# A change to a kernel

A Trainium2 kernel in raw Bass. Each change is traced through the code before it is run; then its result is given, and at the end why.

## The inputs

From the reference program:

~~~python
D_MODEL = 1024
BATCH = 1
SEQ = 1024
DEPTH = 2
QBLOCK = 128
WINDOW = 128
EPS = 1e-6
ROPE_THETA = 10000.0
MLA_HEADS = D_MODEL // 128
MLA_Q_RANK = D_MODEL // 4
MLA_KV_RANK = D_MODEL // 8
MLA_NOPE = 64
MLA_ROPE = 32
MLA_V = 64
SWA_HEADS = D_MODEL // 128
SWA_KV_HEADS = SWA_HEADS // 4
SWA_HEAD_DIM = 64
FOX_HEADS = D_MODEL // 64
FOX_HEAD_DIM = 64
FOX_WIDTH = FOX_HEADS * FOX_HEAD_DIM
FORGET_BIAS_INIT = 2.0
EVEN_WIDTH = MLA_HEADS * MLA_V + SWA_HEADS * SWA_HEAD_DIM
EVEN_SPLITS = (MLA_Q_RANK, MLA_KV_RANK, MLA_ROPE, SWA_HEADS * SWA_HEAD_DIM,
               SWA_KV_HEADS * SWA_HEAD_DIM, SWA_KV_HEADS * SWA_HEAD_DIM, EVEN_WIDTH)
ODD_SPLITS = (FOX_WIDTH, FOX_WIDTH, FOX_WIDTH, FOX_HEADS, FOX_WIDTH)
N_EVEN = (DEPTH + 1) // 2
N_ODD = DEPTH // 2
DEPTH_2 = 1
MIX_WIDTH = D_MODEL
MLSTM_WIDTH = D_MODEL // 2
MLSTM_HEADS = 4
MLSTM_HEAD_DIM = MLSTM_WIDTH // MLSTM_HEADS
CHUNK = 64
CONV_WIDTH = 4
POOL_WIDTH = MIX_WIDTH - MLSTM_WIDTH
MEM_LEN = 256
def setup_inputs(seed=0):
    out = dict(first_inputs(seed))
    for name, value in second_inputs(seed + 1).items():
        if name != "x":
            out[name + "_2"] = value
    return out
def setup_inputs(seed=0):
    import zlib
    import numpy as np
    out = dict(_drawn_inputs(seed))
    spreads = {}
    factors = {'e_g_in': 3.056,
     'e_g_q_a': 8.0,
     'e_g_kv_a': 8.0,
     'e_sinks': 36.514,
     'b_i_2': 64.0,
     'head_norm_g_2': 4.912,
     'router_bias_2': 2.912,
     'ln_moe_b_2': 2.853,
     'o_g_in': 8.0,
     'o_b_f': 5.364,
     'pool_scale_2': 3.677}
    for name, (base, spread) in spreads.items():
        noise = np.random.default_rng([zlib.crc32(name.encode()), seed]).standard_normal(out[name].shape)
        drawn = base * np.exp(spread * noise) if base else spread * noise
        out[name] = __import__('jax').numpy.asarray(drawn.astype(out[name].dtype))
    for name, factor in factors.items():
        out[name] = (out[name] * factor).astype(out[name].dtype)
    return out
~~~

## The kernel

This version passes the check below. Parts that the changes do not touch are left out, as marked.

~~~python
from contextlib import ExitStack
import concourse.bass as bass
from concourse import mybir
F32 = mybir.dt.float32
BF16 = mybir.dt.bfloat16
I32 = mybir.dt.int32
U32 = mybir.dt.uint32
ALU = mybir.AluOpType
ACT = mybir.ActivationFunctionType
AXX = mybir.AxisListType.X
MUL, ADD, SUB, MAX, MIN = ALU.mult, ALU.add, ALU.subtract, ALU.max, ALU.min
S = 1024
D = 1024
NT = 8
# ... lines 15 to 42 left out
KW = 256
class Event:
    def __init__(self, sem, base=0):
        self.sem, self.base, self.n = sem, base, 0
    def block(self, n):
        at = self.n
        self.n += n
        return at
    def again(self, n=0):
        at = self.block(n)
        return Event(self.sem, self.base + at)
class Waits:
    def __init__(self, eng):
        self.eng, self.seen, self.kept = eng, {}, {}
# ... lines 57 to 60 left out
    def wait_ge(self, event, value):
        if value > self.seen.get(id(event), 0):
            self.eng.wait_ge(event.sem, event.base + value)
            self.seen[id(event)] = value
class Chain:
    def __init__(self, eng, sem):
        self.eng, self.sem, self.n = eng, sem, 0
# ... lines 68 to 70 left out
    def done(self):
        self.eng.wait_ge(self.sem, self.n)
def program(nc, x, positions, e_g_in, e_w_in, e_g_q_a, e_w_q_up, e_g_kv_a, e_w_kv_up, e_sinks, e_w_out,
# ... lines 74 to 78 left out
    with ctx:
        def event(name):
            return Event(ctx.enter_context(nc.semaphore(name)))
        vec, act, pe, pool, sync = nc.vector, nc.scalar, nc.tensor, nc.gpsimd, nc.sync
        A = ctx.enter_context(nc.sbuf_tensor("arena", [128, 52920], F32))
# ... lines 84 to 101 left out
        HT = area(32 * KW).rearrange("p (k s) -> p k s", k=8)
        OT = area(32 * KW).rearrange("p (k s) -> p k s", k=8)
        WR = [area(16 * KW) for _ in range(4)]
        X0 = top[0]
        XB = [area(4 * KW) for _ in range(3)]
# ... lines 107 to 111 left out
        def scr(kb, words):
            return SCR[:, int(kb * KW):int(kb * KW) + words]
        def bank(b, n=1):
            return PS[:, 512 * b:512 * (b + n)]
        def cols(buf, t):
            return buf[:, :, 128 * t:128 * t + 128]
        def tiled(buf, k):
            return buf.rearrange("p (k c) -> p k c", k=k)
# ... lines 120 to 125 left out
        def mm(o, a, b, start, stop):
            return pe.matmul(o, a, b, start=start, stop=stop)
        def tr(o, a):
            return pe.transpose(o, a, ident)
        d_w = [event(f"weights_{i}_landed") for i in range(4)]
        w_at = {}
        def weights(name, slot, parts):
            d_w[slot].n += 16 * parts
            w_at[name] = (d_w[slot], d_w[slot].n)
            return WR[slot]
        def landed(eng, name):
            eng.wait_ge(*w_at[name])
        wA = tiled(weights("latents", 0, 1)[:, 0:8 * 416], 8)
        w1 = weights("up", 1, 3)
        wqk, wkv = tiled(w1[:, 0:1536], 2), w1[:, 1536:2560]
        w_g1 = tiled(weights("gates of mla", 2, 1), 8)
        VM = tiled(WR[3], 8)
        w_sq = tiled(weights("queries of swa", 0, 1), 8)
# ... lines 144 to 151 stand in the diff
        w_pmix = tiled(weights("pool mix", 2, 1)[:, 0:512], 4)
        w_o3 = [tiled(weights("out 3a", 3, 1), 8), tiled(weights("out 3b", 1, 1), 8)]
        wx = [tiled(weights(f"memory {j}", turns[j], 1), 8) for j in range(4)]
        wq = [tiled(weights(f"cross {j}", turns[j], 1), 8) for j in range(2)]
        w_o4 = [tiled(weights("out 4a", 3, 1), 8), tiled(weights("out 4b", 1, 1), 8)]
        wgu = [tiled(weights(f"expert {e}", turns[e % 4], 2), 8) for e in range(16)]
        c_v = event("vector_step")
        c_a = event("scalar_step")
        V = Waits(vec)
        C = Waits(act)
        P = Waits(pe)
        G = Waits(pool)
        Y = Waits(sync)
        vs = Chain(vec, c_v.sem)
        cs = Chain(act, c_a.sem)
        gs = Chain(pool, event("pool_step").sem)
# ... lines 168 to 170 left out
        proj_done, res_done = event("projected"), event("added")
# ... lines 172 to 178 left out
        def over(*events):
            return [(e, e.n) for e in events]
        def meet(eng, stage):
            for e, n in stage:
                eng.wait_ge(e, n)
# ... lines 184 to 187 left out
        def load_k(dst, src, event):
            sync.dma_start(dst, src.rearrange("(k p) c -> p k c", p=128)).then_inc(event.sem, 16)
# ... lines 190 to 204 left out
        lat_proj, lat_sq, lat_eps, lat_root = event("latents_projected"), event("latents_squared"), event("latents_variance"), event("latents_root")
        lat_normed, lat_turned, lat_out = event("latents_normed"), event("latents_turned"), event("latents_out")
# ... lines 207 to 215 left out
        def sp_entry():
# ... lines 217 to 228 left out
            for t in range(3, NT):
# ... lines 230 to 233 left out
                if t == 4:
                    for a in range(2):
                        sync.dma_start(wkv[:, 512 * a:512 * a + 512].rearrange("p (h c) -> p h c", h=8),
                                       up[a]).then_inc(d_w[1].sem, 16)
# ... lines 238 to 483 left out
        p_turned, pt_a, pt_v = event("weights_turned"), event("turned_weights_by_act"), event("turned_weights_by_dve")
# ... lines 485 to 804 left out
        def pe_swa():
# ... lines 806 to 809 left out
            for s in range(32 + 3):
                if s < 32:
                    p, t = s // 8, s % 8
                    lo = 128 if t == 0 else 0
# ... lines 814 to 821 left out
                if s >= 5 and s % 4 == 1:
# ... lines 823 to 826 left out
                    for i in range(4 * g, 4 * g + 4):
                        t = i % 8
                        blocks = [1] if t == 0 else [0, 1]
# ... lines 830 to 857 left out
        def act_swa():
# ... lines 859 to 861 left out
            for s in range(32 + 3):
                if s < 32:
                    lo = 128 if s % 8 == 0 else 0
# ... lines 865 to 872 left out
                if 1 <= s <= 32:
                    i = s - 1
                    lo = 128 if i % 8 == 0 else 0
# ... lines 876 to 888 left out
        def dve_swa():
            meet(V, mla_over)
            for s in range(32 + 4):
                if s < 32:
                    p, t = s // 8, s % 8
                    lo = 128 if t == 0 else 0
# ... lines 895 to 957 left out
        def pe_out(st, w, names, before, more=None, ahead=None, made=0):
            meet(P, before)
            for n in names:
                landed(P, n)
            for i in range(NT + 2):
                if i < made:
                    pass
                elif i < NT:
                    sb = bank(2 * (i % 2), 2)
                    P.wait_ge(res_done, st.res + i - 1)
                    for n in range(2):
                        for k in range(NK):
                            m = mm(sb[:, 512 * n:512 * n + 512], OT[:, k, 128 * i:128 * i + 128], w[n][:, k, :], k == 0, k == 7)
                    m.then_inc(proj_done.sem, 1)
                elif i == NT and ahead is not None:
                    ahead()
                if 1 <= i <= NT:
                    P.wait_ge(xn_done, st.xn + i)
                    P.wait_ge(ht_a, st.a + i - 1)
                    P.wait_ge(ht_v, st.v + i - 1)
                    turn_tile(XN[(i - 1) % 2], x_turned)
                if i >= 2 and more is not None:
                    P.wait_ge(ht_a, st.a + i - 1)
                    P.wait_ge(ht_v, st.v + i - 1)
                    more(i - 2)
        def act_turned(st, t):
            C.wait_ge(x_turned, st.turn + 2 * t + 1)
            act.activation(HT[:, 0:4, 128 * t:128 * t + 128], tiled(bank(4), 4), ACT.Copy).then_inc(ht_a.sem, 1)
        def dve_turned(st, t):
            V.wait_ge(x_turned, st.turn + 2 * t + 2)
            vec.tensor_copy(HT[:, 4:8, 128 * t:128 * t + 128], tiled(bank(5), 4)).then_inc(ht_v.sem, 1)
# ... lines 989 to 995 left out
        def act_out_rms(st, before, stored, made=0):
# ... lines 997 to 1002 left out
        def dve_out_sum(st, i, xb):
            buf = XB[i % 3]
            V.wait_ge(proj_done, st.proj + i + 1)
# ... lines 1006 to 1014 left out
        def dve_out_rms(st, before, xb, gains, made=0):
# ... lines 1016 to 1023 left out
        def pool_rms(st):
            for i in range(NT):
                s = ent[i % 3]
                G.wait_ge(eps_done, st.eps + i + 1)
                root(s[:, 2:3], s[:, 1:2]).then_inc(pow_done.sem, 1)
        GN_O = scr(16, 1024)
        out1 = Step(True)
# ... lines 1031 to 1033 left out
        out1_over = over(res_done, xn_done, ht_a, ht_v, x_turned, proj_done)
        def sp_out1():
# ... lines 1036 to 1039 left out
            for t in range(NT):
                Y.wait_ge(res_done, out1.res + t + 1)
                sync.dma_start(x1[128 * t:128 * t + 128, :], XB[t % 3]).then_inc(d_sx[t % 3].sem, 16)
                if t + 3 < NT:
                    Y.wait_ge(xn_done, out1.xn + t + 1)
                    Y.wait_ge(d_sx[t % 3], s_out1[t % 3] + 16 * (t // 3 + 1))
                    load_tile(x[0], t + 3, out1)
        def stored_all(eng):
            for d, n in x1_stored:
                eng.wait_ge(d, n)
        x1_stored = over(*d_sx)
        QF = [scr(8 * i, 1024) for i in range(2)]
# ... lines 1052 to 1063 stand in the diff
        bfc = stats(1)
        d_wf, d_bf = event("forget_weights_landed"), event("forget_bias_landed")
        wf_zero = event("gate_weights_zeroed")
        d_aug = [event(f"decay_rows_landed_{i}") for i in range(4)]
# ... lines 1068 to 1074 stand in the diff
        gates_done = sw_gr.again()
        FOX_STEPS = 16
        fox_kind, fox_place = {}, {}
        def fox_ring(key, eng):
            fox_place[key] = len(fox_place)
            fox_kind[key] = (eng, len([k for k in fox_kind if fox_kind[k][0] == eng]))
        def fox_units(u):
            p, g = u // 2, u % 2
            if g == 0:
                return [("v", p, 0), ("v", p, 1), ("g", p, 0), ("g", p, 1)]
# ... lines 1085 to 1119 stand in the diff
            return [(b, 1, 128 * b) for b in range(4)]
# ... lines 1121 to 1152 stand in the diff
            for k in range(NK):
                m = mm(bank(6 + n)[0:16, :], WF[:, k, 0:16], HT[:, k, 512 * n:512 * n + 512], k == 0, k == 7)
            m.then_inc(ff_proj.sem, 1)
        def pe_fox_ahead():
            P.wait_ge(ht_a, out1.a + 4)
# ... lines 1158 to 1205 stand in the diff
                mm(sb[:, lo:512], KF[p % 2][64 * h:64 * h + 64, 128 * b:128 * b + 128],
                   QF[p % 2][64 * h:64 * h + 64, 512 * g + lo:512 * g + 512], True, True).then_inc(ring_made.sem, 1)
        def pe_fox_values(u):
# ... lines 1209 to 1233 stand in the diff
                    m = tr(bank(4 + half)[:, 128 * j:128 * j + 128], VT[:, 128 * t:128 * t + 128])
                m.then_inc(vt_turned.sem, 1)
        def pe_fox_turn_largest(u):
            for h in range(2):
                P.wait_ge(kmax_done, 2 * u + h + 1)
                if u:
                    P.wait_ge(st_moved, fox_chunks_before(u - 1, h) + len(fox_chunks(u - 1)))
                else:
                    P.wait_ge(lc_out, 1)
                P.wait_ge((vt_a, vt_v)[h], (u + 1) // 2)
# ... lines 1244 to 1252 left out
        def pe_fox():
            meet(P, out1_over)
            pe_forget(1)
            for w, n in (("q", 0), ("k", 0), ("q", 1), ("k", 1)):
                pe_fox_unit((w, 0, n))
            P.wait_ge(decay_done, 2)
            for b in range(8):
# ... lines 1260 to 1296 stand in the diff
                    m.then_inc(proj_done.sem, 1)
        def act_fox_scores(u, blocks):
            p, g = u // 2, u % 2
            for b, h in blocks:
                if b < 4 * g:
# ... lines 1302 to 1314 stand in the diff
            C.wait_ge(ff_biased, 3)
            cs(act.activation(NLC[0:16, :], NLC[0:16, :], ACT.Exp, scale=-1.0))
            cs.done()
            act.activation(NLC[0:16, :], NLC[0:16, :], ACT.Ln, bias=1.0).then_inc(ff_exp.sem, 1)
            for w, n in (("q", 0), ("k", 0), ("q", 1), ("k", 1)):
# ... lines 1320 to 1341 stand in the diff
            p, g = u // 2, u % 2
            at = [0, 0]
            for b in range(4 * g + 4):
                lo = 128 * max(0, b - 4 * g)
                if b >= 4 * g:
                    for h in range(2):
                        key = ("s", u, b, h)
# ... lines 1349 to 1360 stand in the diff
                            at[h] = vs.n
# ... lines 1362 to 1368 stand in the diff
                    else:
                        m.then_inc(kmax_done.sem, 1)
        def dve_fox_move(u, h):
# ... lines 1372 to 1378 stand in the diff
            p, g = u // 2, u % 2
            if u < 15:
                fox_made(V, ("d", u))
# ... lines 1382 to 1388 stand in the diff
            V.wait_ge(gates_done, u + 1)
# ... lines 1390 to 1396 stand in the diff
            V.wait_ge(d_bf, 16)
            for n in range(2):
                V.wait_ge(ff_proj, n + 1)
                vec.tensor_scalar(LC[0:16, 512 * n:512 * n + 512], bank(6 + n)[0:16, :], bfc[0:16, :], None,
                                  ADD).then_inc(ff_biased.sem, 1)
            V.wait_ge(ff_biased, 2)
            lf, e, zz = LC[0:16, :], NLC[0:16, :], XB[2][0:16, :]
            vec.scalar_tensor_tensor(e, lf, -1.0, lf, MUL, MAX).then_inc(ff_biased.sem, 1)
# ... lines 1405 to 1408 left out
            vs(vec.scalar_tensor_tensor(lf, lf, 0.0, e, MIN, SUB))
# ... lines 1410 to 1412 left out
            V.wait_ge(decay_done, 1)
            vec.memset(ONEF, 1.0).then_inc(decay_done.sem, 1)
            V.wait_ge(lc_turned, 1)
            vec.tensor_scalar(XB[2][:, 0:128], bank(5)[:, 0:128], -1.0, None, MUL).then_inc(lc_out.sem, 1)
# ... lines 1417 to 1422 stand in the diff
                    vec.tensor_copy(VF[:, 4:8, :], tiled(bank(5), 4)).then_inc(vt_v.sem, 1)
                    for n in range(2):
                        dve_fox_gate(u // 2, n)
                if u:
                    dve_fox_out(u - 1)
                for h in range(2):
# ... lines 1429 to 1456 stand in the diff
                                m.then_inc(st_sum.sem, 1)
        out2 = Step(True)
        g_out2 = d_g.block(16)
        x_out2 = x_block()
        s_out2 = [d.block(16 * 4) for d in d_sn]
        x2_stored = over(*d_sn)
        out2_over = over(res_done, xn_done, ht_a, ht_v, x_turned, proj_done)
        def sp_out2():
            meet(Y, fox_over)
            load_tile(x1, 2, out2)
            sp_mixer_first()
            for t in range(NT):
                Y.wait_ge(xn_done, out2.xn + t + 1)
# ... lines 1470 to 1473 left out
        class Units:
# ... lines 1475 to 1482 left out
            def bank(self, key):
                return bank(6 + self.of[key][0] % 2)
# ... lines 1485 to 1495 left out
            def made(self, eng, key):
                eng.wait_ge(f_pe, self.p + self.of[key][0] + 1)
        XW = A[:, X0:X0 + 12 * KW]
        CV = [(OT[:, 4, :], OT[:, 5, :]), (scr(4.5, 1024), scr(8.5, 1024))]
# ... lines 1500 to 1510 left out
        NUM = [XW[:, 2080 + 160 * i:2240 + 160 * i] for i in range(5)]
# ... lines 1512 to 1516 left out
        PSC = stats(4)
# ... lines 1518 to 1554 left out
        def load_mix(h):
            for j in range(4):
                at = 512 * j + 128 * h
# ... lines 1558 to 1586 left out
        def pe_mix_qk(h, w, n):
            landed(P, f"mix {h}")
            zb = mix.free(("qk"[w], h, n))
# ... lines 1590 to 1592 left out
        def pe_mix_vo(h, t):
            zb = mix.free(("vo", h, t))
# ... lines 1595 to 1626 left out
        def act_mix_qk(h, w, n):
            zb = zb_of(h, w)
            C.wait_ge(conv_done, (w, 2 - 2 * w)[h] if h < 2 else 2 * h - 1 + w)
            mix.made(C, ("qk"[w], h, n))
            act.activation(zb[:, 3 + 512 * n:515 + 512 * n], mix.bank(("qk"[w], h, n)), ACT.Copy).then_inc(f_a.sem, 1)
        def act_mix_vo(h, t):
# ... lines 1633 to 1635 left out
            zb = mix.bank(("vo", h, t))
# ... lines 1637 to 1648 left out
        def dve_conv(h, w, taps):
# ... lines 1650 to 1652 left out
            cv, ch, zb = CV[h % 2][w], 4 * w + h, zb_of(h, w)
# ... lines 1654 to 1698 left out
        def pe_mixer_ahead():
# ... lines 1700 to 2008 left out
        def dve_out_ln(st, before, xb, gains, stored, per=16):
# ... lines 2010 to 2032 left out
        def act_out_ln(st, before, ahead=None):
# ... lines 2034 to 2305 left out
        TOK, GSL = rt(8), rt(32)
# ... lines 2307 to 2594 left out
        def act_moe():
# ... lines 2596 to 2599 left out
            for x in range(17):
# ... lines 2601 to 2606 left out
                for i in moe_downs(x):
# ... lines 2608 to 2611 left out
                    act.activation(YS[i % 3][:, 0:512], bank((2, 6)[i % 2]), ACT.Identity,
                                   scale=GSL[:, c:c + 1]).then_inc(ys_a.sem, 1)
# ... lines 2614 to 2649 left out
        HS = [scr(40 + 2 * i, 512) for i in range(2)]
# ... lines 2651 to 2692 left out
        def act_all():
            for i in range(128):
                C.wait_ge(fb_z, i + 1)
                C.wait_ge(fb_t, i - 1)
                act.activation(HS[i % 2][:, 256:512], bank(6 + i % 2)[:, 0:256], ACT.Exp, scale=-1.0).then_inc(fb_x.sem, 1)
                C.wait_ge(fb_t, i + 1)
                C.wait_ge(fb_y, i - 1)
                act.activation(HF[i % 2], bank(4 + i % 2)[:, 0:256], ACT.Copy).then_inc(fb_tc.sem, 1)
        def dve_all():
            V.wait_ge(d_put, 384)
            V.wait_ge(fb_x4, 16)
            for i in range(128):
                e, t = i // 8, i % 8
                hs, zb = HS[i % 2], bank(6 + i % 2)
# ... lines 2707 to 2713 left out
                vec.tensor_tensor(hs[:, 0:256], hs[:, 0:256], zb[:, 256:512], MUL).then_inc(fb_h.sem, 1)
                V.wait_ge(fb_y, i + 1)
                V.wait_ge(fb_add, i)
                vec.tensor_tensor(OT[:, t, :], OT[:, t, :], bank(2 * (i % 2), 2), ADD).then_inc(fb_add.sem, 1)
# ... lines 2718 to 2736 left out
        def pool_last():
            for t in range(NT):
                s = lnst[t % 3]
                G.wait_ge(eps_done, fin.eps + t + 1)
                root(s[:, 15:16], s[:, 14:15]).then_inc(pow_done.sem, 1)
        def act_last():
            for t in range(NT):
                s = lnst[t % 3]
                C.wait_ge(mean_scaled, t + 1)
                act.activation(OTf[t], OTf[t], ACT.Identity, scale=s[:, 15:16], bias=s[:, 16:17]).then_inc(last_norm.sem, 1)
        def dve_last_out(t):
            V.wait_ge(d_g, g_moe + 32)
            V.wait_ge(last_norm, t + 1)
            vec.tensor_tensor(OTf[t], OTf[t], XB[0], MUL).then_inc(last_gain.sem, 1)
            V.wait_ge(last_gain, t + 1)
            vec.tensor_tensor(OTf[t], OTf[t], XB[1], ADD).then_inc(xn_done.sem, 1)
# ... lines 2753 to 2774 left out
        def pe_program():
            pe_entry()
            pe_queries()
            pe_mla()
# ... lines 2779 to 2785 stand in the diff
            pe_out(out4, w_o4, ("out 4a", "out 4b"), cross_over, pe_route)
            pe_route_slots()
            pe_moe()
        def act_program():
# ... lines 2790 to 2793 left out
            act_out_rms(out1, swa_over, None)
# ... lines 2795 to 2830 left out
        for eng in (V, C, P, G, Y):
# ... lines 2832 to 2841 left out
        for eng in (V, C, P, G, Y):
# ... lines 2843 to 2890 left out
~~~

## The check

Each version is built for the chip and then run in the instruction-level simulator with its race detector on. The run must end, and the outputs must be finite and agree with the reference within bounds. A version can fail by a data race, a semaphore race, a deadlock, NaN or inf, wrong values, a read of memory that it has not written, or a refusal by the build. The simulator fills memory that was never written with NaN and refuses most reads of bytes that still belong to an earlier tile. The race detector takes semaphore waits and drains, with what follows from them, as order. Queue order serves between TensorE's matmuls and transposes, except in the row-tile case below; on another engine it does not order a compute instruction's write after an earlier compute instruction's read, whatever the distance. It also counts as data races, when nothing orders them, two engines on one PSUM bank and 32-partition quadrant, reads included; two matmuls from different row tiles of one tiling mode into one bank and quadrant; and two Pool instructions in which different Q7 cores both read or both write the same 16 partitions, the cores being counted from each operand's start partition. A wait on an engine's compute instruction covers its earlier compute instructions. Most reads of SBUF or PSUM bytes last written under another tensor's name are refused, padding included.

## Change 1, to the kernel above

~~~diff
--- before.py
+++ after.py
@@ -144,8 +144,13 @@
         w_skv = tiled(weights("keys of swa", 1, 1)[:, 0:2048], 8)
         w_g2 = tiled(weights("gates of swa", 2, 1), 8)
         w_o1 = [tiled(weights("out 1a", 3, 1), 8), tiled(weights("out 1b", 0, 1), 8)]
-        fw = [tiled(weights(f"fox {p}", (1, 3)[p % 2], 4), 8) for p in range(8)]
-        w_o2 = [tiled(weights("out 2a", 3, 1), 8), tiled(weights("out 2b", 1, 1), 8)]
+        for p in range(8):
+            weights(f"fox qk {p}", 2, 2)
+            weights(f"fox vg {p}", 1, 2)
+        fw = [[tiled(WR[1][:, 2048 * i:2048 * i + 2048], 8) for p in range(8)] for i in range(2)]
+        for name, slot in (("out 2b lower", 3), ("out 2b upper", 1), ("out 2a", 0)):
+            weights(name, slot, 1)
+        w_o2 = [tiled(WR[3], 8), tiled(WR[1], 8)]
         turns = (0, 2, 3, 1)
         mw = [tiled(weights(f"mix {h}", turns[h], 4), 8) for h in range(4)]
         w_pin = tiled(weights("pools", 0, 1), 8)
@@ -1052,12 +1057,15 @@
         KF = [scr(8 * i + 4, 1024) for i in range(2)]
         VT = scr(16, 1024)
         VF = tiled(scr(20, 1024), 8)
-        SX = [[tiled(scr(24 + 8 * h, 2048), 4) for h in range(2)], [tiled(WR[0], 8), tiled(WR[2], 8)]]
+        SXB = [[scr(24 + 5 * h, 1280) for h in range(2)], [WR[0], WR[2]]]
+        LEFT = [[scr(34 + 2 * i, 512) for i in range(3)], [scr(56, 512), WR[0][:, 3328:3840], WR[2][:, 3328:3840]]]
+        LEFT = [[tiled(e, 4) for e in s3] for s3 in LEFT]
+        RIGHT = [tiled(WR[3][:, 0:2048], 4), tiled(WR[3][:, 2048:4096], 4), tiled(A[:, X0:X0 + 2048], 4)]
         MR = [scr(40 + 2 * h, 512) for h in range(2)]
         SU = [scr(44 + 2 * h, 512) for h in range(2)]
         RC, MKT = scr(48, 512), scr(50, 512)
         GX = [scr(52 + 2 * n, 512) for n in range(2)]
-        LC, NLC = XB[0], XB[1]
+        LC, NLC = scr(24, 1024), scr(28, 1024)
         NLK = tiled(XB[2][:, 0:128], 8)
         ONEF = XB[2][:, 128:192]
         MX = XB[2][:, 192:200]
@@ -1068,7 +1076,9 @@
         ff_proj, ff_biased, ff_exp, decay_done = event("forget_projected"), event("forget_biased"), event("forget_exp"), event("decay_summed")
         lc_turned, lc_out = (e.again() for e in (q_proj, q_roped))
         ring_made, ring_a, ring_v = (e.again() for e in (s_done, ex_done, mx_done))
-        first_made, first_a = (e.again() for e in (p_turned, pt_a))
+        last_sums, tanh_done = p_turned.again(), pt_a.again()
+        quad_made, quad_a, quad_v = (e.again() for e in (lat_proj, lat_sq, lat_eps))
+        left_made, right_made = lat_root.again(), lat_normed.again()
         kmax_done, kmax_turned, m_known, m_spread = (e.again() for e in (sw_max, sw_turned, sw_added, ws_done))
         st_moved, st_exp, st_sum, st_pv, st_out = (e.again() for e in (pt_v, sw_exp, sw_out, pv_done, og_done))
         vt_turned, vt_a, vt_v = (e.again() for e in (q_turned, qt_a, qt_v))
@@ -1085,35 +1095,57 @@
             return [(w, p + 1, n) for n in range(2) for w in "qk"] if p < 7 else []
         def fox_blocks(u):
             return [(b, h) for b in range(4 * (u % 2) + 4) for h in range(2)]
+        def sx(g, h, b, lo, n=1):
+            if b < 4 * g:
+                return tiled(SXB[g][h][:, 512 * b:512 * (b + n)], n)[:, :, lo:512]
+            d = b - 4 * g
+            at = 2048 * g + 512 * d - 64 * d * (d - 1)
+            return tiled(SXB[g][h][:, at + lo - 128 * d:at + 512 - 128 * d], 1)
+        fox_order = {}
         for w in (("q", 0, 0), ("k", 0, 0), ("q", 0, 1), ("k", 0, 1)):
+            fox_order[w] = len(fox_order)
             fox_ring(w, "a")
         for u in range(FOX_STEPS):
             for b, h in fox_blocks(u):
+                fox_order[("s", u, b, h)] = len(fox_order)
                 fox_ring(("s", u, b, h), "a" if b < 4 * (u % 2) else "v")
             if u >= 1:
+                fox_order[("o", u - 1)] = len(fox_order)
+                fox_order[("d", u - 1)] = len(fox_order)
                 fox_ring(("d", u - 1), "v")
-            for unit in fox_units(u)[1:]:
-                fox_ring(unit, "a")
+        fox_order[("o", 15)] = 6
+        fox_keys = list(fox_order)
         def fox_bank(key):
-            return bank(fox_place[key] % 4)
+            return bank(6 if key == ("o", 15) else fox_order[key] % 4)
         def fox_made(eng, key):
             eng.wait_ge(ring_made, fox_place[key] + 1)
         def fox_emptied(eng, key):
+            if key[0] == "o":
+                eng.wait_ge(st_out, key[1] + 1)
+                return
             by, n = fox_kind[key]
             if by == "a":
                 eng.wait_ge(ring_a, n + 1)
             else:
                 eng.wait_ge(ring_v, n + 1)
-        fox_keys = list(fox_place)
         def fox_free(key):
-            n = fox_place[key]
+            n = fox_order[key]
             if n >= 4:
                 fox_emptied(P, fox_keys[n - 4])
             return fox_bank(key)
-        def fox_first(unit):
-            return unit[0] == "v" and unit[2] == 0 or unit[0] == "q" and unit[2] == 0 and unit[1] > 0
-        def fox_first_n(unit):
-            return 2 * unit[1] if unit[0] == "v" else 2 * unit[1] - 1
+        QUADS = 15
+        def quad_weights(n):
+            q = (n + 1) // 2
+            w = fw[1 - n % 2][q]
+            return ("fox qk" if n % 2 else "fox vg") + f" {q}", [[w[:, 4 * k:4 * k + 4, 128 * r:128 * r + 128] for k in range(2)]
+                                                               for r in range(2)]
+        def quad_places(n):
+            q = (n + 1) // 2
+            if n % 2:
+                return QF[q % 2][:, 0:512], QF[q % 2][:, 512:1024], KF[q % 2][:, 0:512], KF[q % 2][:, 512:1024], 0.125
+            return VT[:, 0:512], VT[:, 512:1024], OT[:, q, 0:512], OT[:, q, 512:1024], 0.5
+        def right_part(k, n):
+            return HT[:, 4 * k:4 * k + 4, 512 * n:512 * n + 512]
         def fox_chunks(u):
             if u % 2:
                 return [(0, 2, 0), (2, 2, 0), (4, 1, 0), (5, 1, 128), (6, 1, 256), (7, 1, 384)]
@@ -1121,32 +1153,33 @@
         def fox_chunks_before(u, h=0):
             return sum(2 * len(fox_chunks(v)) for v in range(u)) + h * len(fox_chunks(u))
         for e, n in ((ring_made, len(fox_place)), (ring_a, len([k for k in fox_kind if fox_kind[k][0] == "a"])),
-                     (ring_v, len([k for k in fox_kind if fox_kind[k][0] == "v"])), (first_made, 16), (first_a, 15),
+                     (ring_v, len([k for k in fox_kind if fox_kind[k][0] == "v"])), (last_sums, 1), (tanh_done, 16), (quad_made, 7 * QUADS), (quad_a, QUADS),
+                     (quad_v, 7 * QUADS), (left_made, QUADS), (right_made, 4),
                      (st_pv, 16), (st_out, 16), (st_sum, 32), (vt_turned, 16), (vt_a, 8), (vt_v, 8), (gates_done, 16)):
             e.block(n)
-        fox_over = over(ring_made, ring_a, ring_v, first_made, first_a, st_pv, st_out, st_sum, vt_turned, vt_a, vt_v, gates_done)
-        def load_fox(p):
-            wo_ = o_w_in[0]
-            for j, at in enumerate((0, 1024, 2048, 3088)):
-                load_k(fw[p][:, :, 128 * j:128 * j + 128], wo_[:, at + 128 * p:at + 128 * p + 128], d_w[(1, 3)[p % 2]])
+        fox_over = over(ring_made, ring_a, ring_v, last_sums, quad_made, quad_a, quad_v, st_pv, st_out, st_sum, vt_turned, vt_a, vt_v, gates_done)
+        def load_fox(i, p):
+            for j in range(2):
+                at = (0, 1024, 2048, 3088)[2 * i + j]
+                load_k(fw[i][p][:, :, 128 * j:128 * j + 128], o_w_in[0][:, at + 128 * p:at + 128 * p + 128], d_w[(2, 1)[i]])
         def sp_fox_first():
             load(WF[:, :, 0:16], o_w_in[0][:, 3072:3088].rearrange("(k p) c -> p k c", p=128), d_wf)
             load(bfc[0:16, :], o_b_f[0].rearrange("(p a) -> p a", a=1), d_bf)
-            load_fox(0)
+            load_fox(0, 0)
+            load_fox(1, 0)
         def sp_fox():
-            Y.wait_ge(proj_done, out1.proj + NT)
-            load_fox(1)
-            stored_all(Y)
-            Y.wait_ge(lc_out, 1)
+            fox_made(Y, ("k", 0, 1))
+            load_fox(0, 1)
+            for n in range(QUADS - 2):
+                Y.wait_ge(quad_made, 7 * n + 7)
+                load_fox(1 - n % 2, (n + 3) // 2)
+            Y.wait_ge(quad_made, 7 * QUADS - 7)
+            load_k(w_o2[1][:, 0:4, :], o_w_out[0][0:512, 512:1024], d_w[3])
+            Y.wait_ge(quad_made, 7 * QUADS)
+            load_k(w_o2[1][:, 4:8, :], o_w_out[0][512:1024, 512:1024], d_w[1])
+            load_k(w_o2[0], o_w_out[0][:, 0:512], d_w[0])
             for t in range(2):
                 load_tile(x1, t, out2)
-            for p in range(8):
-                fox_made(Y, ("g", p, 1))
-                if p + 2 < 8:
-                    load_fox(p + 2)
-                if p == 6:
-                    load_k(w_o2[1], o_w_out[0][:, 512:1024], d_w[1])
-            load_k(w_o2[0], o_w_out[0][:, 0:512], d_w[3])
             Y.wait_ge(vt_turned, 16)
             load(GN_O, row(g_final), d_g)
         def pe_forget(n):
@@ -1158,48 +1191,116 @@
             P.wait_ge(ht_v, out1.v + 4)
             P.wait_ge(d_wf, 16)
             pe_forget(0)
-        def pe_fox_unit(unit, part=0, parts=1):
+        def pe_fox_unit(unit):
             w, q, n = unit
-            j = "qkvg".index(w)
-            if part == 0:
-                landed(P, f"fox {q}")
-                if fox_first(unit):
-                    P.wait_ge(first_a, fox_first_n(unit))
-                    if unit == ("v", 0, 0):
-                        P.wait_ge(ff_biased, 2)
-                else:
-                    fox_free(unit)
-            zb = bank(7) if fox_first(unit) else fox_bank(unit)
-            for k in range(8 * part // parts, 8 * (part + 1) // parts):
-                m = mm(zb, fw[q][:, k, 128 * j:128 * j + 128], HT[:, k, 512 * n:512 * n + 512], k == 0, k == 7)
-            if part == parts - 1:
-                m.then_inc((first_made if fox_first(unit) else ring_made).sem, 1)
+            j = "qk".index(w)
+            landed(P, "fox qk 0")
+            zb = fox_free(unit)
+            for k in range(8):
+                m = mm(zb, fw[0][0][:, k, 128 * j:128 * j + 128], HT[:, k, 512 * n:512 * n + 512], k == 0, k == 7)
+            m.then_inc(ring_made.sem, 1)
         def act_fox_unit(unit):
             w, q, n = unit
-            if fox_first(unit):
-                C.wait_ge(first_made, fox_first_n(unit) + 1)
-                zb, done = bank(7), first_a
+            fox_made(C, unit)
+            j = "qk".index(w)
+            act.activation((QF, KF)[j][0][:, 512 * n:512 * n + 512], fox_bank(unit), ACT.Copy,
+                           scale=(0.125, 1.0)[j]).then_inc(ring_a.sem, 1)
+        def pe_quad(n, j, part=0, parts=1):
+            name, w = quad_weights(n)
+            e = LEFT[n % 2]
+            zb = bank(6 + (7 * n + j) % 2)
+            left, right = ((w[0][0], right_part(0, 0)), (e[1], RIGHT[1]), (w[0][1], right_part(1, 0)), (e[0], RIGHT[0]),
+                           (w[1][0], right_part(0, 1)), (e[2], right_part(1, 1)), (w[1][1], RIGHT[2]))[j]
+            if part == 0:
+                if j == 0:
+                    landed(P, name)
+                    P.wait_ge(ff_biased, 2)
+                    P.wait_ge(quad_v, 7 * n - 1)
+                elif j == 1:
+                    P.wait_ge(left_made, n + 1)
+                    P.wait_ge(right_made, 2)
+                    P.wait_ge(quad_v, 7 * n)
+                elif j == 2:
+                    P.wait_ge(quad_a, n + 1)
+                elif j == 3:
+                    P.wait_ge(quad_v, 7 * n + 1)
+                elif j == 4:
+                    P.wait_ge(quad_v, 7 * n + 2)
+                    P.wait_ge(right_made, 4)
+                elif j == 5:
+                    P.wait_ge(quad_v, 7 * n + 3)
+                else:
+                    P.wait_ge(quad_v, 7 * n + 5)
+                    P.wait_ge(right_made, 3)
+            for k in range(4 * part // parts, 4 * (part + 1) // parts):
+                m = mm(zb, left[:, k, :], right[:, k, :], k == 0, k == 3)
+            if part == parts - 1:
+                m.then_inc(quad_made.sem, 1)
+        def act_quad_first(n):
+            c11, f = quad_places(n)[0], quad_places(n)[4]
+            C.wait_ge(quad_made, 7 * n + 1)
+            if n % 2 == 0:
+                C.wait_ge(vt_turned, n)
+            act.activation(c11, bank(6 + 7 * n % 2), ACT.Copy, scale=f).then_inc(quad_a.sem, 1)
+        def act_gate_tanh(q):
+            for n in range(2):
+                C.wait_ge(quad_v, 14 * q + (7, 5)[n])
+                C.wait_ge(gates_done, 2 * q - 1 + n)
+                act.activation(GX[n], OT[:, q, 512 * n:512 * n + 512], ACT.Tanh, scale=0.5).then_inc(tanh_done.sem, 1)
+        def dve_quad(n, j):
+            c11, c12, c21, c22, f = quad_places(n)
+            zb = bank(6 + (7 * n + j) % 2)
+            V.wait_ge(quad_made, 7 * n + j + 1)
+            if j == 1:
+                V.wait_ge(quad_a, n + 1)
+                vec.scalar_tensor_tensor(c21, zb, f, c11, MUL, ADD).then_inc(quad_v.sem, 1)
+            elif j == 2:
+                vec.scalar_tensor_tensor(c11, zb, f, c11, MUL, ADD).then_inc(quad_v.sem, 1)
+            elif j == 3:
+                V.wait_ge(quad_v, 7 * n + 1)
+                vec.scalar_tensor_tensor(c12, zb, f, c21, MUL, ADD).then_inc(quad_v.sem, 1)
+            elif j == 4:
+                V.wait_ge(quad_v, 7 * n + 3)
+                vec.scalar_tensor_tensor(c21, c21, 1.0 / f, zb, MUL, ADD).then_inc(quad_v.sem, 1)
+                vec.scalar_tensor_tensor(c22, c12, 1.0 / f, zb, MUL, ADD).then_inc(quad_v.sem, 1)
+            elif j == 5:
+                vec.scalar_tensor_tensor(c12, zb, f, c12, MUL, ADD).then_inc(quad_v.sem, 1)
             else:
-                fox_made(C, unit)
-                zb, done = fox_bank(unit), ring_a
-            if w in "qk":
-                act.activation((QF, KF)["qk".index(w)][q % 2][:, 512 * n:512 * n + 512], zb, ACT.Copy,
-                               scale=(0.125, 1.0)["qk".index(w)]).then_inc(done.sem, 1)
-            elif w == "v":
-                C.wait_ge(vt_turned, 2 * q)
-                act.activation(VT[:, 512 * n:512 * n + 512], zb, ACT.Copy, scale=0.5).then_inc(done.sem, 1)
-            else:
-                C.wait_ge(gates_done, 2 * q - 1 + n)
-                act.activation(GX[n], zb, ACT.Tanh, scale=0.5)
-                act.activation(OT[:, q, 512 * n:512 * n + 512], zb, ACT.Copy).then_inc(done.sem, 1)
+                V.wait_ge(quad_v, 7 * n + 4)
+                vec.tensor_tensor(c21, c21, zb, ADD).then_inc(quad_v.sem, 1)
+        def pool_left(n):
+            name, w = quad_weights(n)
+            e = LEFT[n % 2]
+            landed(G, name)
+            if n >= 2:
+                G.wait_ge(quad_made, 7 * n - 7)
+            gs(pool.tensor_tensor(e[0], w[1][0], w[1][1], ADD))
+            gs.done()
+            gs(pool.tensor_tensor(e[1], e[0], w[0][0], SUB))
+            gs(pool.tensor_tensor(w[1][0], w[0][0], w[1][0], SUB))
+            gs.done()
+            pool.tensor_tensor(e[2], w[0][1], e[1], SUB).then_inc(left_made.sem, 1)
+        def pool_right():
+            b11, b12, b21, b22 = right_part(0, 0), right_part(0, 1), right_part(1, 0), right_part(1, 1)
+            pool.tensor_tensor(RIGHT[0], b12, b11, SUB).then_inc(right_made.sem, 1)
+            G.wait_ge(right_made, 1)
+            pool.tensor_tensor(RIGHT[1], b22, RIGHT[0], SUB).then_inc(right_made.sem, 1)
+            stored_all(G)
+            G.wait_ge(right_made, 2)
+            pool.tensor_tensor(RIGHT[2], b21, RIGHT[1], SUB).then_inc(right_made.sem, 1)
+            G.wait_ge(ff_proj, 2)
+            fox_made(G, ("k", 0, 1))
+            pool.tensor_tensor(b12, b22, b12, SUB).then_inc(right_made.sem, 1)
         def dve_fox_gate(q, n):
-            fox_emptied(V, ("g", q, n))
+            V.wait_ge(tanh_done, 2 * q + n + 1)
             g = OT[:, q, 512 * n:512 * n + 512]
             vec.scalar_tensor_tensor(g, GX[n], 1.0, g, ADD, MUL).then_inc(gates_done.sem, 1)
         def pe_fox_scores(u, blocks):
             p, g = u // 2, u % 2
-            fox_emptied_q = ("k", p, 1)
-            fox_emptied(P, fox_emptied_q)
+            if p == 0:
+                fox_emptied(P, ("k", 0, 1))
+            else:
+                P.wait_ge(quad_v, 14 * p)
             for b, h in blocks:
                 lo = 128 * max(0, b - 4 * g)
                 sb = fox_free(("s", u, b, h))
@@ -1209,25 +1310,23 @@
             p, g = u // 2, u % 2
             last = 4 * g + 3
             P.wait_ge(st_exp, fox_chunks_before(u + 1))
-            P.wait_ge(st_out, u)
+            ob = fox_free(("o", u)) if u < 15 else bank(6)
             P.wait_ge(vt_a, p + 1)
             P.wait_ge(vt_v, p + 1)
             for b in range(last + 1):
                 lo = 128 * max(0, b - 4 * g)
                 for h in range(2):
-                    m = mm(bank(6)[64 * h:64 * h + 64, lo:512], VF[:, b, 64 * h:64 * h + 64], SX[g][h][:, b, lo:512],
+                    m = mm(ob[64 * h:64 * h + 64, lo:512], VF[:, b, 64 * h:64 * h + 64], sx(g, h, b, lo)[:, 0, :],
                            b == 0, b == last)
             m.then_inc(st_pv.sem, 1)
         def pe_fox_sums(u, db):
             for h in range(2):
                 P.wait_ge(st_sum, 2 * u + h + 1)
                 m = mm(db[64 * h:64 * h + 64, :], ONEF, SU[h], True, True)
-            m.then_inc((ring_made if u < 15 else first_made).sem, 1)
+            m.then_inc((ring_made if u < 15 else last_sums).sem, 1)
         def pe_fox_turn_values(p):
             P.wait_ge(st_moved, fox_chunks_before(2 * p + 1))
-            first = ("v", p, 0)
-            P.wait_ge(first_a, fox_first_n(first) + 1)
-            fox_emptied(P, ("v", p, 1))
+            P.wait_ge(quad_v, 14 * p + 6)
             for half in range(2):
                 for j in range(4):
                     t = 4 * half + j
@@ -1260,37 +1359,40 @@
                 m = pe.transpose(bank(5)[:, 16 * b:16 * b + 16], LC[0:16, 128 * b:128 * b + 128], ident[0:16, 0:16])
             m.then_inc(lc_turned.sem, 1)
             for u in range(FOX_STEPS):
-                blocks, units = fox_blocks(u), fox_units(u)
-                n = len(blocks) // 4
-                for c in range(n):
+                blocks, quad = fox_blocks(u), u < QUADS
+                for c in range(len(blocks) // 4):
                     pe_fox_scores(u, blocks[4 * c:4 * c + 4])
-                    if units:
-                        pe_fox_unit(units[0], c, n)
+                    if quad and u % 2 == 0:
+                        pe_quad(u, c)
+                    elif quad:
+                        pe_quad(u, c // 2, c % 2, 2)
                 if u % 2:
                     pe_fox_turn_values(u // 2)
                 if u:
                     pe_fox_values(u - 1)
                     pe_fox_sums(u - 1, fox_free(("d", u - 1)))
                 pe_fox_turn_largest(u)
-                if units:
-                    pe_fox_unit(units[1])
+                if quad:
+                    pe_quad(u, 2)
+                    pe_quad(u, 3)
                 else:
                     pe_fox_out_ahead(((0, 1),))
                 pe_fox_spread_largest(u)
-                if units:
-                    pe_fox_unit(units[2])
-                    pe_fox_unit(units[3])
+                if quad:
+                    for j in range(4, 7):
+                        pe_quad(u, j)
                 else:
                     pe_fox_out_ahead(((1, 1), (0, 0)))
+            P.wait_ge(quad_v, 7 * QUADS)
             pe_fox_values(15)
-            P.wait_ge(first_a, 15)
             pe_fox_sums(15, bank(7))
             pe_fox_out_ahead(((1, 0),))
         def pe_fox_out_ahead(parts):
             P.wait_ge(st_out, 15)
             for i, n in parts:
-                landed(P, ("out 2a", "out 2b")[n])
-                fox_emptied(P, fox_keys[-1])
+                for name in (("out 2a",), ("out 2b lower", "out 2b upper"))[n]:
+                    landed(P, name)
+                fox_emptied(P, ("d", 14))
                 for k in range(NK):
                     m = mm(bank(2 * i + n), OT[:, k, 128 * i:128 * i + 128], w_o2[n][:, k, :], k == 0, k == 7)
                 if n == 0:
@@ -1302,13 +1404,13 @@
                     fox_made(C, ("s", u, b, h))
                     C.wait_ge(st_pv, u - 1)
                     C.wait_ge(st_sum, 2 * u - 2)
-                    act.activation(SX[g][h][:, b, :], fox_bank(("s", u, b, h)), ACT.Identity,
+                    act.activation(sx(g, h, b, 0)[:, 0, :], fox_bank(("s", u, b, h)), ACT.Identity,
                                    bias=NLK[:, b, 2 * p + h:2 * p + h + 1]).then_inc(ring_a.sem, 1)
         def act_fox_exp(u, h):
             g = u % 2
             for i, (b, n, lo) in enumerate(fox_chunks(u)):
                 C.wait_ge(st_moved, fox_chunks_before(u, h) + i + 1)
-                w = SX[g][h][:, b:b + n, lo:512]
+                w = sx(g, h, b, lo, n)
                 act.activation(w, w, ACT.Exp).then_inc(st_exp.sem, 1)
         def act_fox():
             meet(C, out1_over)
@@ -1320,22 +1422,17 @@
                 act_fox_unit((w, 0, n))
             C.wait_ge(lc_out, 1)
             for u in range(FOX_STEPS):
-                blocks, units = fox_blocks(u), fox_units(u)
-                act_fox_scores(u, blocks)
-                if units:
-                    act_fox_unit(units[0])
+                act_fox_scores(u, fox_blocks(u))
+                if u < QUADS:
+                    act_quad_first(u)
                 if u % 2:
                     C.wait_ge(vt_turned, u)
                     C.wait_ge(st_pv, u - 1)
                     act.activation(VF[:, 0:4, :], tiled(bank(4), 4), ACT.Copy).then_inc(vt_a.sem, 1)
-                if units:
-                    act_fox_unit(units[1])
                 act_fox_exp(u, 0)
-                if units:
-                    act_fox_unit(units[2])
                 act_fox_exp(u, 1)
-                if units:
-                    act_fox_unit(units[3])
+                if u % 2 == 0:
+                    act_gate_tanh(u // 2)
             C.wait_ge(gates_done, 16)
             act_out_squares(out2, 0, None)
         def dve_fox_largest(u):
@@ -1349,12 +1446,12 @@
                         fox_made(V, key)
                         V.wait_ge(st_pv, u - 1)
                         V.wait_ge(st_sum, 2 * u - 2)
-                        vec.scalar_tensor_tensor(SX[g][h][:, b, lo:512], fox_bank(key)[:, lo:512],
+                        vec.scalar_tensor_tensor(sx(g, h, b, lo)[:, 0, :], fox_bank(key)[:, lo:512],
                                                  NLK[:, b, 2 * p + h:2 * p + h + 1], MKT[:, 0:512 - lo], ADD,
                                                  ADD).then_inc(ring_v.sem, 1)
                 for h in range(2):
                     fox_emptied(V, ("s", u, b, h))
-                    s, mr = SX[g][h][:, b, lo:512], MR[h][:, lo:512]
+                    s, mr = sx(g, h, b, lo)[:, 0, :], MR[h][:, lo:512]
                     if b == 0:
                         if g == 0:
                             vs(vec.tensor_copy(mr, s))
@@ -1362,7 +1459,7 @@
                         continue
                     if at[h]:
                         vec.wait_ge(vs.sem, at[h])
-                    m = vec.tensor_tensor(mr, SX[g][h][:, 0, :] if g and b == 1 else mr, s, MAX)
+                    m = vec.tensor_tensor(mr, sx(g, h, 0, 0)[:, 0, :] if g and b == 1 else mr, s, MAX)
                     if b < 4 * g + 3:
                         vs(m)
                         at[h] = vs.n
@@ -1372,7 +1469,7 @@
             g = u % 2
             V.wait_ge(m_spread, 2 * u + h + 1)
             for b, n, lo in fox_chunks(u):
-                w = SX[g][h][:, b:b + n, lo:512]
+                w = sx(g, h, b, lo, n)
                 vec.tensor_tensor(w, w, tiled(bank(4 + h)[:, lo:512], 1).to_broadcast([128, n, 512 - lo]),
                                   ADD).then_inc(st_moved.sem, 1)
         def dve_fox_out(u):
@@ -1382,7 +1479,7 @@
                 vec.reciprocal(RC, fox_bank(("d", u))).then_inc(ring_v.sem, 1)
                 fox_emptied(V, ("d", u))
             else:
-                V.wait_ge(first_made, 16)
+                V.wait_ge(last_sums, 1)
                 vs(vec.reciprocal(RC, bank(7)))
                 vs.done()
             o = OT[:, p, 512 * g:512 * g + 512]
@@ -1390,7 +1487,7 @@
             vs(vec.tensor_tensor(o, o, RC, MUL))
             V.wait_ge(st_pv, u + 1)
             vs.done()
-            vec.tensor_tensor(o, o, bank(6), MUL).then_inc(st_out.sem, 1)
+            vec.tensor_tensor(o, o, fox_bank(("o", u)), MUL).then_inc(st_out.sem, 1)
         def dve_fox():
             meet(V, out1_over)
             stored_all(V)
@@ -1417,6 +1514,8 @@
             V.wait_ge(lc_out, 1)
             for u in range(FOX_STEPS):
                 dve_fox_largest(u)
+                if u < QUADS:
+                    dve_quad(u, 1)
                 if u % 2:
                     V.wait_ge(vt_turned, u + 1)
                     V.wait_ge(st_pv, u - 1)
@@ -1429,28 +1528,41 @@
                     V.wait_ge(kmax_turned, 2 * u + h + 1)
                     vec.tensor_reduce(MX[:, 4 * h:4 * h + 4], tiled(bank(4 + h), 4), AXX, MAX,
                                       negate=True).then_inc(m_known.sem, 1)
-                for h in range(2):
-                    dve_fox_move(u, h)
+                if u < QUADS:
+                    dve_quad(u, 2)
+                    dve_quad(u, 3)
+                dve_fox_move(u, 0)
+                if u < QUADS:
+                    dve_quad(u, 4)
+                dve_fox_move(u, 1)
+                if u < QUADS:
+                    dve_quad(u, 5)
+                    dve_quad(u, 6)
             dve_out_sum(out2, 0, x_out2)
             dve_out_norm(out2, 0, g_out2 + 16)
             dve_fox_out(15)
         def pool_fox():
+            meet(G, out1_over)
+            pool_right()
+            pool_left(0)
             for u in range(FOX_STEPS):
                 g = u % 2
+                if u + 1 < QUADS:
+                    pool_left(u + 1)
                 for h in range(2):
                     for i, (b, n, lo) in enumerate(fox_chunks(u)):
                         G.wait_ge(st_exp, fox_chunks_before(u, h) + i + 1)
                         if i == 0 and u:
                             fox_made(G, ("d", u - 1))
                         for c in range(b, b + n):
-                            s, su = SX[g][h][:, c, lo:512], SU[h][:, lo:512]
+                            s, su = sx(g, h, c, lo)[:, 0, :], SU[h][:, lo:512]
                             if c == 0:
                                 if g == 0:
                                     gs(pool.tensor_copy(su, s))
                                 continue
                             if c > 1 or g == 0:
                                 gs.done()
-                            m = pool.tensor_tensor(su, SX[g][h][:, 0, :] if g and c == 1 else su, s, ADD)
+                            m = pool.tensor_tensor(su, sx(g, h, 0, 0)[:, 0, :] if g and c == 1 else su, s, ADD)
                             if c < 4 * g + 3:
                                 gs(m)
                             else:
@@ -2779,7 +2891,7 @@
             pe_swa()
             pe_out(out1, w_o1, ("out 1a", "out 1b"), swa_over, ahead=pe_fox_ahead)
             pe_fox()
-            pe_out(out2, w_o2, ("out 2a", "out 2b"), fox_over, ahead=pe_mixer_ahead, made=2)
+            pe_out(out2, w_o2, ("out 2a", "out 2b lower", "out 2b upper"), fox_over, ahead=pe_mixer_ahead, made=2)
             pe_mixer()
             pe_out(out3, w_o3, ("out 3a", "out 3b"), mix_over, ahead=pe_cross_ahead)
             pe_cross()
~~~

### Trace

1. Hunks in order.
- Weights: `fox qk p` on slot 2, `fox vg p` on slot 1, both in halves of WR[1]. `out 2b lower/upper` go on d_w[3]/d_w[1] and `out 2a` on d_w[0].
- Buffers: packed SXB, LEFT, RIGHT; LC/NLC move to scr 24 and 28.
- Events: quad_made/a/v, left_made, right_made, last_sums, tanh_done.
- Ring: `fox_order` now holds ("o",u); projections leave it except the first four. Helpers are sx, quad_weights, quad_places and right_part.
- sp_fox: new load schedule.
- PE: seven products per quad in banks 6/7, values in ring banks.
- ACT: first product, tanh of the gate.
- DVE: six products combined per quad.
- Pool: left and right sums.
- pe_out(out2): three names.

2. Algebra. Pool makes e0=A21+A22, e1=e0-A11, w[1][0]=A11-A21, e2=A12-e1. The right sums are R0=B12-B11, R1=B22-R0, R2=B21-R1, and b12=B22-B12. With f: c11=f·P1, c21=f(P1+P6), c11+=f·P2, c12=c21+f·P5. At j=4, c21/f+P7 and c12/f+P7 (C22). At j=5, c12+=f·P3, and at j=6, c21 adds A22·(B21-R1), which is the Winograd term with the right sign. The values are right, with 0.125 on q only and 0.5 on v only.

3. Packed scores. For g=1, d=0..3 start at 2048, 2560, 2944, 3200 with lengths 512, 384, 256, 128, ending at 3328, where LEFT[1] begins. For g=0 the end is 1280 = 5·KW, so h=1 starts at scr 29 and ends at 34, where LEFT[0] begins. Chunks with n=2 occur only for b<4. This closes. LEFT[1][0] is scr 56..58; the size of SCR is in left-out lines.

4. Loads. `load_fox(0, 1)` follows ("k",0,1). n=0 loads vg 1 after quad_made 7, n=1 loads qk 2 after 14, n=12 loads vg 7 after 91. Lower WR[1] is overwritten after 98 (quad 13, qk 7), upper WR[1] and WR[3] after 105. Each landed wait is passed before the next increment of its semaphore. `out 2a` is waited for by PE before `pe_fox_values(15)`, whose st_pv is in fox_over, so the mixer loads come later. Closed. The call site of sp_fox_first is left out.

5. Ring. At step u the order is scores, ("o",u-1), ("d",u-1), matching `pe_fox_values` then `pe_fox_sums`. A key two places after "d" meets "o" four back and waits st_out u, given by `dve_fox_out(u-1)` in DVE step u, ahead of step u+1. There is no cycle. `pe_fox_out_ahead` needs st_out 15, and DVE reaches that after all scores of u=15 are emptied. Closed.

6. Banks 6/7. Product 7n+j reuses the bank of 7n+j-2. DVE counts per quad are j1:1, j2:2, j3:3, j4:5, j5:6, j6:7. The waits are j0: 7n-1 (j5 of n-1), j1: 7n, j2: quad_a n+1, j3: 7n+1, j4: 7n+2, j5: 7n+3, j6: 7n+5. Each is the emptier of that bank. For n=0, `ff_biased, 2` clears banks 6 and 7. Finally `P.wait_ge(quad_v, 7 * QUADS)` precedes values(15) and sums(15). No bank conflict.

7. Pool. `gs.done()` sits between the e0 write and its readers, and before e2 is made. Reuse of LEFT waits quad_made 7n-7, which is quad n-2 complete. `pool_right` overwrites b12 after right_made 2, ff_proj 2 and ("k",0,1), so its PE readers and its own reader are done. RIGHT[2] lies over XB[0]/XB[1] and `stored_all(G)` precedes it. Closed.

8. ACT. Writing VT waits vt_turned n, which for quad 2q is the turn of pair q-1. Tanh waits quad_v 14q+7 for c21 and 14q+5 for c22, and GX reuse waits gates_done. Closed.

9. DVE order between its own instructions, where queue order does not cover a write after an earlier read. For j=1 to j=2: j1 reads c11 (`vec.scalar_tensor_tensor(c21, zb, f, c11, MUL, ADD)`) and j2 writes c11. For u≥1, `dve_fox_out(u-1)` between them issues vs instructions and `vs.done()`, which covers j1. For u=0 that call is skipped. The waits between are kmax_turned 1 and 2, then quad_made 3. PE reached those through kmax_done, incremented in `dve_fox_largest(0)` before j1, and through quad_a 1 from ACT. None follows j1. Is VT[:,0:512] then a race at quad 0? On the printed lines, yes; a piece of the turn of the largest is left out, so one more pair is tested.

10. j=4 to j=5. The second j4 instruction is `vec.scalar_tensor_tensor(c22, c12, 1.0 / f, zb, MUL, ADD)`, reading c12 and giving quad_v 7n+5. j5 is `vec.scalar_tensor_tensor(c12, zb, f, c12, MUL, ADD)`, writing c12, and its only own wait is `quad_made, 7 * n + 6`. Does that imply 7n+5? PE's j5 waits `quad_v, 7 * n + 3`; j4 waits 7n+2 and right_made 4. These reach only j3. The 7n+5 wait comes with PE's j6, after j5. Between them on DVE stands `dve_fox_move(u, 1)`, which waits m_spread 2u+2. PE makes that in `pe_fox_spread_largest(u)`, issued before its j4 product, so it cannot follow DVE's j4. No vs.done() lies there. For n=0 the bytes are VT[:,512:1024], for n=1 QF[1][:,512:1024]. The write after the read is unordered in all 15 quads.

11. j=3 to j=4 on c21: `V.wait_ge(quad_v, 7 * n + 3)` closes it. At j=6, `quad_v, 7 * n + 4` closes the read of the new c21. The VectorE page of the Trainium skill warns that its pipeline flush is no data-visibility fence.

12. Weighing: arithmetic, ring, banks, loads and Pool sums close. The DVE WAR at quad 0 on c11, then on c12 in every quad, has no semaphore path. The values would likely still be right, but the forecast is that the race detector reports a data race in SBUF, first within quad 0.

Verdict before the run: it fails with a data race (chance of passing: 14 in 100).

### Result

The version passed the check. It also gave the right result on a Trainium2 chip.

## Why change 1 passed

A near version failed with a semaphore race:

~~~text
SemaphoreRace: PE (I-2795) waits for semaphore $103 weights_3_landed >= 16, which can be met by SP (I-78) (incremented it to 16) and also by SP (I-84) (incremented it to 48): on hardware the wait may pass after either.
~~~

From that version to this one (the hunks that bear on the fault; 9 others are left out):

~~~diff
--- before.py
+++ after.py
@@ -146,5 +146,5 @@
         w_o1 = [tiled(weights("out 1a", 3, 1), 8), tiled(weights("out 1b", 0, 1), 8)]
         for p in range(8):
-            weights(f"fox qk {p}", 3, 2)
+            weights(f"fox qk {p}", 2, 2)
             weights(f"fox vg {p}", 1, 2)
         fw = [[tiled(WR[1][:, 2048 * i:2048 * i + 2048], 8) for p in range(8)] for i in range(2)]
@@ -1162,5 +1162,5 @@
             for j in range(2):
                 at = (0, 1024, 2048, 3088)[2 * i + j]
-                load_k(fw[i][p][:, :, 128 * j:128 * j + 128], o_w_in[0][:, at + 128 * p:at + 128 * p + 128], d_w[(3, 1)[i]])
+                load_k(fw[i][p][:, :, 128 * j:128 * j + 128], o_w_in[0][:, at + 128 * p:at + 128 * p + 128], d_w[(2, 1)[i]])
         def sp_fox_first():
             load(WF[:, :, 0:16], o_w_in[0][:, 3072:3088].rearrange("(k p) c -> p k c", p=128), d_wf)
~~~

The easiest place to break is the choice of landing semaphore. Early loads of projection weights must not raise a count on which PE still has to test an older value, unless they are ordered after the increments that this value counts. In the near version `weights(f"fox qk {p}", 3, 2)` and `d_w[(3, 1)[i]]` put fox qk 0 behind "out 1a" on `weights_3_landed`. "out 1a" is the 16 of I-78, and the two fox qk 0 loads bring the count to 32 and 48, the latter by I-84. Nothing ordered those two increments after the wait of I-2795 for 16, likely `landed(P, "out 1a")`, or after the increment to 16 by I-78.

This version uses slot 2 and `d_w[(2, 1)[i]]`. The next increment of `d_w[3]` is "out 2b lower", after `Y.wait_ge(quad_made, 7 * QUADS - 7)`, and PE reaches that count only past `pe_out(out1, ...)`. The old kernel loaded fox 1 on slot 3 only after `Y.wait_ge(proj_done, out1.proj + NT)`. The deciding rule, one wait met by two increments, comes from the message.

The two DVE write-after-read pairs show no semaphore path in print, yet the run accepts them. Both writers, `vec.scalar_tensor_tensor(c11, zb, f, c11, MUL, ADD)` and the j=5 form on `c12`, also read the bytes they write. Likely the detector then keeps only the newest read of that engine; not run.

The trace in hindsight. Steps 9 and 10 went wrong. Step 10 found no wait for 7n+5 before j=5, which is correct, and so is "The write after the read is unordered in all 15 quads"; only the report that it forecast from this was wrong. It was assumed that the stated check rule fires on an in-place update whose earlier reader read the same slice on the same engine. The pass contradicts that application; nothing printed proves the exemption, so the forecast should have carried less certainty. The printed code shows that j=2 and j=5 are in place, while the true hand-over of data at j=4 and j=6 does have waits, which was a hint only.

Step 4 closed the landing semaphores with one general sentence and never compared "out 1a" on slot 3 with the new loads, where the near version broke. Step 5 miscounted one place: "o" is placed just before "d", so the key that meets "o" four back stands three places after "d", not two; its wait on st_out u and the absence of a cycle are unaffected. The counts recomputed in steps 4, 6 and 7 hold. Step 12 carried the false race report of steps 9 and 10 into the verdict; its claim that values would likely be right agrees with both runs.

To carry over. When weight loads move between shared landing semaphores, check for each slot that the first new increment is ordered after the last wait on the previous load, or after the increments which that wait counts. An in-place DVE update after another read of the same slice on the same engine is weak ground for a confident race forecast.
